# A change to a kernel

A Trainium2 kernel in raw Bass. Each change is traced through the code before it is run; then its result is given, and at the end why.

## The inputs

From the reference program:

~~~python
D_MODEL = 1024
BATCH = 1
SEQ = 512
DEPTH = 1
GRID_W = 64
CTX_LEN = 256
FF_HALF = 2816
F_GROUPS = 4
F_GROUP_DIM = 128
F_WIDTH = F_GROUPS * F_GROUP_DIM
M_HEADS = 4
M_HEAD_DIM = 256
M_WIDTH = M_HEADS * M_HEAD_DIM
CONV_K = 3
CHUNK = 128
N_ADA = 9
EPS = 1e-6
COL_F = 0
COL_Q = COL_F + F_WIDTH
COL_K = COL_Q + M_WIDTH
COL_V = COL_K + M_WIDTH
COL_O = COL_V + M_WIDTH
COL_GATES = COL_O + M_WIDTH
COL_BR = COL_GATES + 4 * M_HEADS
IN_WIDTH = COL_BR + 2 * D_MODEL
DN_HEADS = 8
DN_HEAD_DIM = 128
DN_DIM = DN_HEADS * DN_HEAD_DIM
DN_CHUNK = 64
CONV_WIDTH = 4
SGU_GROUPS = 8
SGU_GROUP_DIM = 128
SGU_DIM = SGU_GROUPS * SGU_GROUP_DIM
SGU_CHUNK = 128
N_GROUPS = 4
EXPERTS_PER_GROUP = 4
N_EXPERTS = N_GROUPS * EXPERTS_PER_GROUP
TOP_K_IN_GROUP = 2
EXPERT_FF = 256
DEEPNORM_ALPHA = (2.0 * DEPTH) ** 0.25
DEEPNORM_BETA = (8.0 * DEPTH) ** -0.25
LN_EPS = 1e-5
NORM_EPS = 1e-6
PROJ_SIZES = (3 * DN_DIM, DN_DIM, DN_HEADS, DN_HEADS, 2 * SGU_DIM, D_MODEL, D_MODEL)
def setup_inputs(seed=0):
    out = dict(first_inputs(seed))
    for name, value in second_inputs(seed + 1).items():
        if name != "x":
            out[name + "_2"] = value
    return out
def setup_inputs(seed=0):
    import zlib
    import numpy as np
    out = dict(_drawn_inputs(seed))
    spreads = {}
    factors = {'conv_b': 36.957,
     'head_g': 2.782,
     'sgu_ln_g_2': 5.486,
     'sgu_ln_b_2': 30.532,
     'router_group_b_2': 6.702,
     'router_expert_b_2': 29.398,
     'ln2_b_2': 2.851,
     'dn_norm_g_2': 2.803,
     'spatial_b_2': 2.76}
    for name, (base, spread) in spreads.items():
        noise = np.random.default_rng([zlib.crc32(name.encode()), seed]).standard_normal(out[name].shape)
        drawn = base * np.exp(spread * noise) if base else spread * noise
        out[name] = __import__('jax').numpy.asarray(drawn.astype(out[name].dtype))
    for name, factor in factors.items():
        out[name] = (out[name] * factor).astype(out[name].dtype)
    return out
~~~

## The kernel

This version passes the check below. Parts that the changes do not touch are left out, as marked.

~~~python
import numpy as np
import concourse.bass as bass
from concourse import mybir
F32 = mybir.dt.float32
F32R = mybir.dt.float32r
ALU = mybir.AluOpType
ACT = mybir.ActivationFunctionType
ds = bass.ds
P = 128
D = 1024
KT = D // P
T = 512
TC = 256
# ... lines 14 to 17 left out
MH = 4
DH = 256
NCH = T // P
NCC = TC // P
DNH = 8
NE = 16
# ... lines 24 to 26 left out
NBLK = 7
NSTAT = 4
EPG = NE // 4
NSTEP = NBLK * EPG
REC = D + 8
RING_RAW, RING_W = 6, 6
# ... lines 33 to 39 left out
TMP = CONST + 4608
MAIN = TMP + 5 * W * 4 + 1024
# ... lines 42 to 46 left out
PARAM_AT = {}
# ... lines 48 to 58 left out
START = {}
# ... lines 60 to 66 left out
class Stage:
    def __init__(self, e, name):
        self.e, self.nc, self.name, self.used = e, e.nc, name, []
    def sem(self, name):
        s = self.nc.alloc_semaphore(f"{self.name}_{name}")
        self.used.append(s)
        return s
# ... lines 74 to 83 left out
def slots(eng, a, b, body, straight=False):
    at = 0
    for name, n, _ in STREAM:
        lo, hi = max(a, at), min(b, at + n)
# ... lines 88 to 103 left out
    sp, e.loaded_upto = (e.loaded_upto, min(upto + 2, NSLOTS)), max(e.loaded_upto, min(upto + 2, NSLOTS))
# ... lines 105 to 135 left out
def pe_feature_major(e, p, kt, ntile, xh, xl, ctx, between=None, ready=None):
    done = None
    order = [(n, k) for k in range(kt) for n in range(ntile)] if ready is not None else \
        [(n, k) for n in range(ntile) for k in range(kt)]
    for n, k in order:
# ... lines 141 to 145 left out
        done = three_pass(e, e.bank[2 * p + n][:, :], e.whi[p][:, at:at + P], e.wlo[p][:, at:at + P],
                          xh[:, k, 0:T], xl[:, k, 0:T], k == 0, k == kt - 1)
    if ctx:
        for n in range(ntile):
            for k in range(kt):
                at = (n * kt + k) * P
                done = three_pass(e, e.bank[4 + p][:, n * TC:(n + 1) * TC], e.whi[p][:, at:at + P],
                                  e.wlo[p][:, at:at + P], xh[:, k, T:W], xl[:, k, T:W], k == 0, k == kt - 1)
    return done
def pe_token_major(e, p, ncol, xh, xl, ctx):
    done = None
    for t in range(NCH + (NCC if ctx else 0)):
        bank = e.bank[2 * p + t // 2] if t < NCH else e.bank[4 + p]
        out = bank[:, (t % 2) * ncol:(t % 2 + 1) * ncol]
        for k in range(KT):
            col = slice(k * ncol, (k + 1) * ncol)
            tok = slice(t * P, (t + 1) * P)
            e.nc.tensor.matmul(out, xh[:, k, tok], e.whi[p][:, col], start=k == 0, stop=False)
            e.nc.tensor.matmul(out, xh[:, k, tok], e.wlo[p][:, col], start=False, stop=False)
            done = e.nc.tensor.matmul(out, xl[:, k, tok], e.whi[p][:, col], start=False, stop=k == KT - 1)
# ... lines 166 to 174 left out
        self.e, self.st = e, Stage(e, "cond")
# ... lines 176 to 180 left out
        self.used, self.parted, self.turned, self.mixed, self.chain = (
            self.st.sem(n) for n in ("used", "parted", "turned", "mixed", "chain"))
# ... lines 183 to 201 left out
        e, V = self.e, self.e.nc.vector
# ... lines 203 to 249 left out
def prologue(e):
    st = Stage(e, "ada")
# ... lines 252 to 257 left out
    params_in, x_in, used, parted, turned, silu, ones_set, consts_set, chain = (
        st.sem(n) for n in ("params_in", "x_in", "used", "parted", "turned", "silu", "ones_set", "consts_set", "chain"))
# ... lines 260 to 323 left out
        st.sem(n) for n in ("squared", "summed", "mean_ready", "std_ready", "rstd_ready"))
# ... lines 325 to 376 left out
        self.e, self.st, self.w, self.y, self.uh, self.ul = e, Stage(e, name), w, y, uh, ul
        self.acc, self.post, self.pre, self.store = acc, post, pre, store
# ... lines 379 to 481 left out
def ffn(e, name, up, down, w, htiles, uh, ul, y, hid_at, front=None, late_load=None, cond=None):
    st = Stage(e, name)
# ... lines 484 to 493 left out
    with nc.Block() as block:
# ... lines 495 to 515 left out
        def _(pe):
            if front is not None:
                front.pe(pe)
            for half in range(2):
# ... lines 520 to 537 left out
                d0, d1 = START[f"{down}{half}"]
# ... lines 539 to 673 left out
        for st in r.stages:
            st.close()
def project_1(e, uh, ul, K, Q, V, XF, bias_tok, front, rows):
    st = Stage(e, "proj")
# ... lines 678 to 688 left out
    with nc.Block() as block:
# ... lines 690 to 702 left out
        def _(pe):
# ... lines 704 to 718 left out
            x0, x1 = START["wxf"]
# ... lines 720 to 756 left out
        def _(dve):
            front.dve(dve)
            def conv(w, conv_at, m0):
                def body(nm, i, p, g, ih, gh):
                    dve.wait_ge(e.acc_free, g + 1)
                    for n in range(2):
# ... lines 763 to 771 left out
                        for c, _ in parts_of(w):
                            lo, hi = c.start, c.stop
# ... lines 774 to 777 left out
                        for c, _ in parts_of(w):
                            lo, hi = c.start, c.stop
# ... lines 780 to 802 left out
            x0, x1 = START["wxf"]
# ... lines 804 to 818 left out
class ScanRows:
    def __init__(self, e, GR, LF, B, RM, ZERO, MP, GC, AE):
        self.e, self.st = e, Stage(e, "rows")
# ... lines 822 to 837 left out
    def link(self, dve, ins):
        self.linked += 1
        ins.then_inc(self.chain, 1)
        dve.wait_ge(self.chain, self.linked)
    def dve_gates(self, dve):
        nc, R, link = self.e.nc, 36, self.link
# ... lines 844 to 847 left out
        nc, R, link = self.e.nc, 36, self.link
# ... lines 849 to 861 left out
        nc, link, walk = self.e.nc, self.link, self.walk
# ... lines 863 to 874 left out
    def dve_rows(self, dve):
        B, RM = self.B, self.RM
        self.e.nc.vector.scalar_tensor_tensor(B[:, :], B[:, :], -1.0, RM[:, :], ALU.mult, ALU.subtract
                                              ).then_inc(self.rows_ready, 1)
# ... lines 879 to 881 left out
        for m, (rows, bank, at) in enumerate(((self.LF, 6, 0), (self.B, 6, n * R), (self.GR, 7, 0))):
# ... lines 883 to 894 left out
def scan(e, Q, K, V, C, S, HT, RM, LF, GC, AE, DEC, SEL, MASK, tnum_at):
    st = Stage(e, "scan")
# ... lines 897 to 907 left out
    W1, WM = (st.sb(n, [P, MH, P], TMP + m * 2048) for m, n in enumerate(("w1", "wm")))
# ... lines 909 to 912 left out
    sel_in, zeroed, dec_psum, dec_ready, turned, kept, bc_done, w1_done, wm_done, sw_done, kw_done, num_done, inter_done, aged, upd_done,         c_done, t_done, rd_done, h_first, h_scaled, h_again, chain = (
# ... lines 914 to 927 left out
    with nc.Block() as block:
# ... lines 929 to 934 left out
        def _(pe):
            def turn(n):
                kind, c, m = turns[n]
# ... lines 938 to 1003 left out
        def _(act):
            def keep(n):
                kind, c, m = turns[n]
# ... lines 1007 to 1082 left out
        def _(dve):
            done = [0]
            def link(ins):
                done[0] += 1
                ins.then_inc(chain, 1)
                dve.wait_ge(chain, done[0])
# ... lines 1089 to 1153 left out
class TurnGate:
    def __init__(self, e, name, x, heads, rstd, gain, gate, oh, ol, factor=None):
        self.e, self.st, self.heads, self.wide, self.factor = e, Stage(e, name), heads, D // heads, factor
# ... lines 1157 to 1161 left out
        self.chain, self.ms_ready, self.sd_ready, self.scaled, self.turned, self.v_ready, self.hi_ready, self.lo_ready = (
            self.st.sem(n) for n in ("chain", "ms_ready", "sd_ready", "scaled", "turned", "v_ready", "hi_ready",
                                     "lo_ready"))
    def dve_norm(self, dve):
        nc, done = self.e.nc, [0]
        def link(ins):
            done[0] += 1
            ins.then_inc(self.chain, 1)
            dve.wait_ge(self.chain, done[0])
# ... lines 1171 to 1180 left out
        ins = nc.vector.tensor_tensor(self.ms[:, :], self.ms[:, :], self.mv[:, :, 1], ALU.add)
        if f is not None:
            link(ins)
            link(nc.vector.tensor_tensor(self.ms[:, :], self.ms[:, :], f, ALU.mult))
            ins = nc.vector.tensor_tensor(self.ms[:, :], self.ms[:, :], f, ALU.mult)
# ... lines 1186 to 1228 left out
    st = Stage(e, "four")
# ... lines 1230 to 1235 left out
        st.sem(n) for n in ("const_in", "ab_psum", "ab_ready", "y_psum", "y_ready", "hi_ready", "lo_ready", "u_in"))
# ... lines 1237 to 1319 left out
    st = Stage(e, seg + "_s")
# ... lines 1321 to 1355 left out
    st = Stage(e, seg)
# ... lines 1357 to 1385 left out
class DeltaRows:
    def __init__(self, e, GR, R, SEL, COL, GL, at):
        self.e, self.st, self.GR, self.R, self.SEL, self.COL, self.GL = e, Stage(e, "drows"), GR, R, SEL, COL, GL
# ... lines 1389 to 1391 left out
        self.sel_in, self.x_ready, self.abs_ready, self.exp_ready, self.ln_ready, self.beta_ready, self.g_ready, \
            self.kd_pre, self.rows_ready, self.col_psum, self.col_ready, self.gl_ready, self.chain = (
                self.st.sem(n) for n in ("sel_in", "x_ready", "abs_ready", "exp_ready", "ln_ready", "beta_ready",
# ... lines 1395 to 1398 left out
    def act_rows(self, act):
        nc, e, R, x, t1, t2, H = self.e.nc, self.e, self.R, self.x, self.t1, self.t2, DNH
        db, al = PARAM_AT["dt_bias"], PARAM_AT["a_log"]
# ... lines 1402 to 1417 left out
    def dve_rows(self, dve):
        nc, R, x, t1, zero = self.e.nc, self.R, self.x, self.t1, self.zero
        done = [0]
        def link(ins):
            done[0] += 1
            ins.then_inc(self.chain, 1)
            dve.wait_ge(self.chain, done[0])
        dve.wait_ge(self.sel_in, 16)
        link(nc.vector.memset(zero[:, :], 0.0))
        dve.wait_ge(self.ln_ready, 1)
        link(nc.vector.scalar_tensor_tensor(x[:, :], x[:, :], 0.0, t1[:, :], ALU.max, ALU.add))
        link(nc.vector.tensor_scalar(x[:, :], x[:, :], self.ea[:, 0:1], -1.0, ALU.mult, ALU.mult))
        for c in range(NCH):
            cc = slice(c * P, (c + 1) * P)
            last = nc.vector.tensor_tensor_scan(R[:, 0, cc], zero[:, cc], x[:, cc], 0.0, ALU.add, ALU.add)
        last.then_inc(self.g_ready, 1)
        dve.wait_ge(self.g_ready, 1)
        for c in range(NCH):
            cc = slice(c * P, (c + 1) * P)
            last = nc.vector.tensor_scalar(x[:, cc], R[:, 0, cc], R[:, 0, (c + 1) * P - 1:(c + 1) * P], -1.0,
                                           ALU.subtract, ALU.mult)
        last.then_inc(self.kd_pre, 1)
# ... lines 1440 to 1460 left out
def project_2(e, xh, xl, QF, KF, KT_, VT, GR, RQ, CN, CK, front, rows, at):
    st = Stage(e, "proj2")
# ... lines 1463 to 1467 left out
    con_done, tap_done, silu_done, spilled, turned, kept, squared, r2_done, rr_done, chain = (
        st.sem(n) for n in ("con_done", "tap_done", "silu_done", "spilled", "turned", "kept", "squared", "r2_done",
# ... lines 1470 to 1480 left out
    with nc.Block() as block:
# ... lines 1482 to 1570 left out
        def _(dve):
            front.dve(dve)
            done = [0]
            def link(ins):
                done[0] += 1
                ins.then_inc(chain, 1)
                dve.wait_ge(chain, done[0])
# ... lines 1578 to 1593 left out
            def columns():
# ... lines 1595 to 1597 left out
                nc.vector.reciprocal(R2[:, :, :], R2[:, :, :]).then_inc(r2_done, 1)
# ... lines 1599 to 1618 left out
def delta(e, QF, KF, KT_, VT, R, SEL, COL, CN, CK, GL, LMASK, DMASK, area):
    st = Stage(e, "delta")
# ... lines 1621 to 1629 left out
    N, X, XT = ([halves(f"{n}{r}") for r in range(2)] for n in ("n", "x", "xt"))
# ... lines 1631 to 1633 left out
    EA, EB = half("ea"), half("eb")
# ... lines 1635 to 1637 left out
    s = {n: st.sem(n) for n in names}
# ... lines 1639 to 1656 left out
    with nc.Block() as block:
# ... lines 1658 to 1663 left out
        def _(pe):
# ... lines 1665 to 1685 left out
            def first_turn(c, x):
                wait(pe, "x1", 2 * c + x + 1)
# ... lines 1688 to 1787 left out
        def _(act):
            def decay(c, x):
                wait(act, "dec", 2 * c + x + 1)
                nc.scalar.activation(EA[:, :], EA[:, :], ACT.Exp)
                nc.scalar.activation(EB[:, :], EB[:, :], ACT.Exp, scale=-1.0).then_inc(s["dec_exp"], 1)
# ... lines 1793 to 1801 left out
            def turn(c, m, x):
                wait(act, "t_psum", tstep(c, m, x) + 1)
                wait(act, "xy_psum", step(c, m, x) + 1)
                nc.scalar.activation(X[c % 2][x][:, :], e.bank[x][:, :], ACT.Copy).then_inc(s["x_ready"], 1)
# ... lines 1806 to 1849 left out
        def _(pool):
# ... lines 1851 to 1858 left out
            def lowest(c, x):
# ... lines 1860 to 1862 left out
                nc.gpsimd.tensor_tensor(four(X[c % 2][x]), four(N[c % 2][x]), mask(0), ALU.mult).then_inc(s["l0"], 1)
# ... lines 1864 to 1890 left out
        def _(dve):
# ... lines 1892 to 1914 left out
            def unit(c, x):
                wait(dve, "l0", 2 * c + x + 1)
                nc.vector.scalar_tensor_tensor(four(X[c % 2][x]), four(X[c % 2][x]), -1.0,
                                               e.ident[:, :].unsqueeze(1).to_broadcast([P, 4, P]),
                                               ALU.mult, ALU.add).then_inc(s["x1"], 1)
# ... lines 1920 to 1964 left out
def sgu_project(e, xh, xl, VT, LNP, UG):
    st = Stage(e, "sguv")
# ... lines 1967 to 1969 left out
    rs = st.sb("rs", [P, NCH], TMP + 320)
    nrm = [st.sb(f"nrm{r}", [P, D], TMP + 1024 + r * D * 4) for r in range(2)]
    ln_in, gelu_done, var_ready, std_ready, chain = (st.sem(n) for n in ("ln_in", "gelu_done", "var_ready", "std_ready",
# ... lines 1973 to 1976 left out
    with nc.Block() as block:
# ... lines 1978 to 1996 left out
        def _(act):
# ... lines 1998 to 2006 left out
            nc.scalar.activation(rs[:, :], mv[:, :, 1], ACT.Sqrt, bias=e.eps[:, 1:2]).then_inc(std_ready, 1)
# ... lines 2008 to 2014 left out
        def _(dve):
            done = [0]
            def link(ins):
                done[0] += 1
                ins.then_inc(chain, 1)
                dve.wait_ge(chain, done[0])
# ... lines 2021 to 2037 left out
class Spatial:
    def __init__(self, e, VT, UG, WS, SB, gh, gl):
        self.e, self.st = e, Stage(e, "spat")
# ... lines 2041 to 2045 left out
        self.ws_in, self.w_ready, self.mixed, self.t_ready, self.v_ready, self.hi_ready, self.lo_ready = (
            self.st.sem(n) for n in ("ws_in", "w_ready", "mixed", "t_ready", "v_ready", "hi_ready", "lo_ready"))
# ... lines 2048 to 2093 left out
class OutRows:
    def __init__(self, e, yh, yl, X, XR, LN1, at):
        self.e, self.st, self.yh, self.yl, self.ready = e, Stage(e, "late"), yh, yl, None
        self.X, self.XR, self.LN1 = X, XR, LN1
        self.a, self.b = START["w_out2"]
        sb = self.st.sb
        self.hi, self.lo = (sb(n, [P, 2, T], TMP + 8192 + m * 4096, F32R) for m, n in enumerate(("xth", "xtl")))
# ... lines 2101 to 2104 left out
        self.sd, self.rs = sb("sd", [P, NCH], at + 5920), sb("rs", [P, NCH], at + 5952)
        self.MC = sb("mc", [P, NCH, 32], at + 5984)
        self.res_in, self.rw_in, self.ln_in, self.res_turned, self.res_rows, self.rwh_ready, self.rwl_ready, \
            self.gw_ready, self.const_psum, self.turned, self.hi_ready, self.lo_ready, self.routed, self.mv_ready, \
            self.sd_ready, self.chain, self.half_row, self.row_ready = (self.st.sem(n) for n in (
# ... lines 2110 to 2120 left out
    def sp_second(self, sp):
        self.ready(sp, KT - 1)
        sp.dma_start(self.LN1[:, :], self.e.dram["ln1_rows"]).then_inc(self.ln_in, 16)
# ... lines 2124 to 2144 left out
    def pe(self, pe):
        nc, e = self.e.nc, self.e
        def product(p, t, k):
            out = e.bank[2 * p + t // 2][:, (t % 2) * 256:(t % 2 + 1) * 256]
            col, tok = slice(k * 256, (k + 1) * 256), slice(t * P, (t + 1) * P)
# ... lines 2150 to 2163 left out
        def route(i):
# ... lines 2165 to 2167 left out
            for t in range(NCH):
                out, tok = e.bank[6][:, (NCH * i + t) * 32:(NCH * i + t + 1) * 32], slice(t * P, (t + 1) * P)
# ... lines 2170 to 2221 left out
    def dve_slots(self, dve):
# ... lines 2223 to 2232 left out
        for i in range(self.b - self.a):
# ... lines 2234 to 2238 left out
            for t in range(NCH):
                last = nc.vector.tensor_tensor(self.X[:, t, cols], self.X[:, t, cols],
# ... lines 2241 to 2243 left out
            for t in range(NCH):
                last = nc.vector.bn_stats(self.stats[:, t, i, :], self.X[:, t, cols])
# ... lines 2246 to 2250 left out
    def link(self, dve, ins):
        self.linked += 1
        ins.then_inc(self.chain, 1)
        dve.wait_ge(self.chain, self.linked)
    def dve_low(self, dve, i):
        if i:
            dve.wait_ge(self.routed, i)
        for n in range(2):
            dve.wait_ge(self.hi_ready, 2 * i + n + 1)
# ... lines 2260 to 2266 stand in the diff
        each = lambda x: x.unsqueeze(2).to_broadcast([P, NCH, 32])
        dve.wait_ge(self.const_psum, 1)
        link(nc.vector.tensor_copy(self.CC[:, 0, :], e.bank[7][:, 0:32]))
        link(nc.vector.tensor_tensor(self.CC[:, 1, :], e.bank[7][:, 32:64], self.RB[:, :], ALU.add))
        dve.wait_ge(self.mv_ready, 1)
# ... lines 2272 to 2293 stand in the diff
        self.tok, self.dest, self.gsel = tok, dest, gsel
        off = [TMP + 4096]
        def small(n, *dims):
            t = self.st.sb(n, [P] + list(dims), off[0])
            off[0] += (int(np.prod(dims)) * 4 + 31) // 32 * 32
            return t
        self.PRI, self.BASE0 = small("pri", 4), small("base0", 4)
        self.LG, self.EX, self.M1, self.EQ, self.MG, self.IN, self.TM, self.MA, self.MB, self.M2, self.ED, self.SM, \
            self.GP, self.W1, self.W2, self.CI = (small(n, NCH, c) for n, c in (
# ... lines 2303 to 2317 stand in the diff
        sp.dma_start(self.BASE0[:, :], d["group_base"]).then_inc(self.const_in, 16)
        sp.dma_start(self.TRI[:, :], d["before"]).then_inc(self.const_in, 16)
        sp.dma_start(self.tok[:, :, D:REC], d["rec_tail"]).then_inc(self.const_in, 16)
    def pe_count(self, pe):
        nc, e = self.e.nc, self.e
# ... lines 2323 to 2329 stand in the diff
        act.wait_ge(self.e1_pre, 1)
        nc.scalar.activation(self.EX[:, :, :], self.TM[:, :, :], ACT.Exp).then_inc(self.e1_ready, 1)
    def act_second(self, act):
        act.wait_ge(self.e2_pre, 1)
        self.e.nc.scalar.activation(self.ED[:, :, :], self.SM[:, :, :], ACT.Exp).then_inc(self.e2_ready, 1)
    def pool(self, pool, xs, scattered):
        nc = self.e.nc
        pool.wait_ge(self.dest_ready, 1)
        pool.wait_ge(self.rec_ready, 1)
        for t in range(NCH):
            pool.wait_ge(self.late.row_ready, t + 1)
            nc.gpsimd.indirect_dma_start(out=xs, out_offset=bass.IndirectOffsetOnAxis(ap=self.dest[:, t:t + 1], axis=0),
                                         in_=self.tok[:, t, :], in_offset=None).then_inc(scattered, 16)
    def dve(self, dve):
        e, nc = self.e, self.e.nc
        done = [0]
        V = nc.vector
        AX = mybir.AxisListType.X
        def link(ins):
            done[0] += 1
            ins.then_inc(self.chain, 1)
            dve.wait_ge(self.chain, done[0])
        def wide(x, n=4):
            return x.to_broadcast([P, NCH, n])
        def every(x):
            return x[:, 0, :].unsqueeze(1).to_broadcast([P, NCH, 4])
        EQ, MG, MA, MB, M1, M2, IN, TM, GP, EX, ED, SM, W1, W2, CI, LG = (
            self.EQ, self.MG, self.MA, self.MB, self.M1, self.M2, self.IN, self.TM, self.GP, self.EX, self.ED, self.SM,
            self.W1, self.W2, self.CI, self.LG)
        pri = self.PRI[:, :].unsqueeze(1).to_broadcast([P, NCH, 4])
        def first_max(out, logits, top, last_sem=None):
            link(V.tensor_tensor(EQ[:, :, :], logits, wide(top[:, :, :]), ALU.is_equal))
            link(V.tensor_tensor(EQ[:, :, :], EQ[:, :, :], pri, ALU.mult))
            link(V.tensor_reduce(M2[:, :, :], EQ[:, :, :], AX, ALU.max))
            if last_sem is None:
                link(V.tensor_tensor(out[:, :, :], EQ[:, :, :], wide(M2[:, :, :]), ALU.is_equal))
            else:
# ... lines 2367 to 2434 stand in the diff
    I32, U32 = mybir.dt.int32, mybir.dt.uint32
    tok = st.sb("tok", [P, NCH, REC], MAIN + 81920)
    XB = [st.sb(f"xb{r}", [P, REC], MAIN + 98432 + r * REC * 4) for r in range(2)]
    raw = [st.sb(f"raw{r}", [P, 2048], MAIN + 32768 + r * 8192) for r in range(RING_RAW)]
    w_at = [BASE, BASE + 16384, BASE + 32768, MAIN, MAIN + 114944, MAIN + 81920]
    wh = [st.sb(f"wh{r}", [P, 2048], w_at[r], F32R) for r in range(RING_W)]
    wl = [st.sb(f"wl{r}", [P, 2048], w_at[r] + 8192, F32R) for r in range(RING_W)]
    xsh = [st.sb(f"xsh{r}", [P, KT, P], MAIN + 16384 + r * 4096, F32R) for r in range(2)]
# ... lines 2443 to 2447 left out
    dest = st.sb("dest", [P, NCH], MAIN + 139520, U32)
    gsel = st.sb("gsel", [P, 3], MAIN + 139552, I32)
# ... lines 2450 to 2452 left out
    rs = [st.sb(f"rs{r}", [P, 1], MAIN + 139840 + r * 32) for r in range(2)]
    sd = [st.sb(f"sd{r}", [P, 1], MAIN + 139904 + r * 32) for r in range(2)]
    route = Grouping(e, late, tok, dest, gsel)
    landed = [st.sem(f"landed{r}") for r in range(RING_RAW)]
    xb_in = [st.sem(f"xb_in{r}") for r in range(2)]
    out_done = [st.sem(f"out_done{r}") for r in range(2)]
    init_done, scattered, lnp_in, hi_done, lo_done, pe_slot, silu_done, gate_done, pe_turn, hh_done, hl_done, \
        x_turn, xh_done, xs_ready, evac_done, stat_done, mv_done, sd_done, rs_done, rows_done, gain_done, y_done = (
            st.sem(n) for n in ("init_done", "scattered", "lnp_in", "hi_done", "lo_done", "pe_slot",
# ... lines 2462 to 2465 left out
    for x in range(NSTEP):
        order += [("A", x), ("B", x)] + ([("D", x - 1)] if x else [])
    order.append(("D", NSTEP - 1))
    slot = {key: s for s, key in enumerate(order)}
    def lo_ready(eng, s):
        eng.wait_ge(lo_done, s + 1)
    sp_span, pool_span = feed_ahead(e, late.b)
    with nc.Block() as block:
        @block.sync
        def _(sp):
            products_sp(e, sp, lead, (sp_span[0], late.a + 1))
            late.sp_first(sp)
            feed_sp(e, sp, (late.a + 1, sp_span[1]))
            late.sp_second(sp)
            route.sp(sp)
            sp.dma_start(e.dram["xs"], e.dram["moe_init"]).then_inc(init_done, 16)
            group = [None] * 3
            for s, (kind, x) in enumerate(order):
                b, j = x // EPG, 3 * (x % EPG) + "ABD".index(kind)
                if s == RING_RAW:
                    sp.wait_ge(scattered, 16 * NCH)
# ... lines 2487 to 2496 stand in the diff
                    sp.wait_ge(late.res_rows, 2 * NCH)
                if s == 12:
                    sp.dma_start(LNP[:, :], e.dram["ln2_rows"]).then_inc(lnp_in, 16)
                if b < NSTAT:
# ... lines 2501 to 2510 stand in the diff
        def _(pool):
            feed_pool(e, pool, pool_span)
            def deliver(b):
                r = b % 2
                pool.wait_ge(y_done, b + 1)
                pool.wait_ge(rows_done, b + 1)
                nc.gpsimd.indirect_dma_start(out=e.dram["out"], out_offset=bass.IndirectOffsetOnAxis(
                    ap=rows[r][:, :], axis=0), in_=Y[r][:, :], in_offset=None).then_inc(out_done[r], 16)
            pool.wait_ge(init_done, 16)
            route.pool(pool, e.dram["xs"], scattered)
            for b in range(NBLK):
                deliver(b)
        @block.tensor
        def _(pe):
            products_pe(e, pe, lead)
            late.pe(pe)
            route.pe_count(pe)
            def turn_block(b):
                pe.wait_ge(xb_in[b % 2], 16 * (b // 2) + 16)
# ... lines 2530 to 2559 left out
            def down(x):
# ... lines 2561 to 2563 left out
                if j == 0 and b:
                    pe.wait_ge(evac_done, b)
# ... lines 2566 to 2588 left out
        def _(act):
            products_act(e, act, lead)
            late.act(act)
            def hi(s):
                act.wait_ge(landed[s % RING_RAW], 16 * (s // RING_RAW) + 16)
                if s >= RING_W:
                    act.wait_ge(pe_slot, s - RING_W + 1)
                nc.scalar.activation(wh[s % RING_W][:, :], raw[s % RING_RAW][:, :], ACT.Copy).then_inc(hi_done, 1)
            def x_hi(b):
                act.wait_ge(x_turn, b + 1)
                if b >= 2:
                    act.wait_ge(pe_slot, slot["B", EPG * (b - 1) - 1] + 1)
                for n in range(2):
                    last = nc.scalar.activation(xsh[b % 2][:, 4 * n:4 * n + 4, :],
                                                e.bank[6 + n][:, :].rearrange("p (k t) -> p k t", t=P), ACT.Copy)
                last.then_inc(xh_done, 1)
            def silu(x):
                act.wait_ge(pe_slot, slot["B", x] + 1)
# ... lines 2607 to 2609 left out
            def hidden(x):
                act.wait_ge(pe_turn, x + 1)
                if x >= 2:
                    act.wait_ge(pe_slot, slot["D", x - 2] + 1)
# ... lines 2614 to 2618 left out
            route.act_logits(act)
            act.wait_ge(e.slot_done, late.b)
            for s in range(4):
                hi(s)
                if s == 1:
                    route.act_second(act)
            act.wait_ge(late.row_ready, NCH)
            hi(4)
            x_hi(0)
# ... lines 2628 to 2633 stand in the diff
                    hi(slot["A", x + 2])
                if x < NSTEP:
# ... lines 2636 to 2647 stand in the diff
            products_dve(e, dve, lead)
            late.dve_slots(dve)
            route.dve(dve)
            def lo(s):
                dve.wait_ge(hi_done, s + 1)
                nc.vector.tensor_tensor(wl[s % RING_W][:, :], raw[s % RING_RAW][:, :], wh[s % RING_W][:, :].bitcast(F32),
                                        ALU.subtract).then_inc(lo_done, 1)
            def x_lo(b):
                dve.wait_ge(xh_done, b + 1)
                for n in range(2):
                    last = nc.vector.tensor_tensor(xsl[b % 2][:, 4 * n:4 * n + 4, :],
                                                   e.bank[6 + n][:, :].rearrange("p (k t) -> p k t", t=P),
                                                   xsh[b % 2][:, 4 * n:4 * n + 4, :].bitcast(F32), ALU.subtract)
                last.then_inc(xs_ready, 1)
            def gate(x):
                b, j = x // EPG, x % EPG
                dve.wait_ge(silu_done, x + 1)
                dve.wait_ge(xb_in[b % 2], 16 * (b // 2) + 16)
                if x >= 2:
                    dve.wait_ge(pe_turn, x - 1)
                nc.vector.scalar_tensor_tensor(h[x % 2][:, :], sil[x % 2][:, :], XB[b % 2][:, D + j:D + j + 1],
                                               e.bank[x % 2][:, EFF:2 * EFF], ALU.mult, ALU.mult).then_inc(gate_done, 1)
            def hidden_lo(x):
                dve.wait_ge(hh_done, x + 1)
                nc.vector.tensor_tensor(hl[x % 2][:, :], e.bank[2 + x % 2][:, 0:EFF], hh[x % 2][:, :].bitcast(F32),
                                        ALU.subtract).then_inc(hl_done, 1)
            def evacuate(b):
                r = b % 2
                dve.wait_ge(pe_slot, slot["D", EPG * b + EPG - 1] + 1)
# ... lines 2677 to 2682 left out
                last.then_inc(evac_done, 1)
                nc.vector.tensor_copy(rows[r][:, :], XB[r][:, D + 4:D + 5]).then_inc(rows_done, 1)
            def normalise(b):
                r = b % 2
                dve.wait_ge(evac_done, b + 1)
# ... lines 2688 to 2692 left out
            def centre(b):
                r = b % 2
                dve.wait_ge(sd_done, b + 1)
                nc.vector.reciprocal(rs[r][:, :], sd[r][:, :]).then_inc(rs_done, 1)
                dve.wait_ge(rs_done, b + 1)
                dve.wait_ge(mv_done, b + 1)
                if b == 0:
                    dve.wait_ge(lnp_in, 16)
                nc.vector.scalar_tensor_tensor(Y[r][:, :], Y[r][:, :], mv[r][:, 0:1], LNP[:, 0:D], ALU.subtract, ALU.mult
                                               ).then_inc(gain_done, 1)
# ... lines 2703 to 2716 stand in the diff
                    gate(x)
                if x % EPG == 0 and x:
# ... lines 2719 to 2731 stand in the diff
        for stage in r.stages:
            stage.close()
    late.st.close()
    route.st.close()
    st.close()
def layout_stream(w, kt, ntile, order=None):
    k, n = w.shape
    v = w.reshape(k // P, P, n // P, P).transpose(2, 1, 0, 3)
# ... lines 2740 to 2758 left out
def layout_inputs(i):
    g = {n: np.asarray(v) for n, v in i.items()}
    dram = {}
# ... lines 2762 to 2765 left out
    xf, q, k, v, o, gt, gf, gm = np.split(w_in, np.cumsum([512, 1024, 1024, 1024, 1024, 16, 1024]), axis=1)
# ... lines 2767 to 2804 left out
        dram[n] = layout_stream(m, KT, 2)
# ... lines 2806 to 2847 left out
    tok, ch = np.kron(dft(T // 64), dft(64)), dft(P)
# ... lines 2849 to 2855 left out
    e.nc, e.dram, e.cleared = nc, dram, []
# ... lines 2857 to 2869 left out
    e.ident, e.ones, e.mean_ones = (resident(n, [P, P]) for n in ("ident", "ones", "mean_ones"))
    e.one_col, e.eps = resident("one_col", [P, 1]), resident("eps", [P, 2])
    e.bank = [nc.alloc_psum_tensor(f"bank{b}", [P, 512], F32) for b in range(8)]
# ... lines 2873 to 2876 left out
def program(nc, dram):
# ... lines 2878 to 2889 left out
    K, V, Q = at("K", [P, KT, W], 74752), at("V", [P, NCH + NCC, D + MH], 99328), at("Q", [P, KT, T], 124032)
# ... lines 2891 to 2941 left out
    back_in = [back.sem(f"in{k}") for k in range(4)]
# ... lines 2943 to 2966 left out
    X, XR, LN1 = at("X2", [P, NCH, D], 114944), at("XR2", [P, KT, T], 65536), at("LN1", [P, 2 * D], 106688)
    late = OutRows(e, yh, yl, X, XR, LN1, MAIN + 131328)
    mixed, late.ready = product_gate_split(e, "w_sgu", gh, gl, GS, GD, yh, yl,
                                           ready=lambda pe, k: pe.wait_ge(space.lo_ready, k + 1),
                                           pe_last=late.pe_first, act_last=late.act_first)
# ... lines 2972 to 2978 left out
    dram = {n[:-5]: nc.dram_tensor(n, a.shape, F32, kind="ExternalInput").ap() for n, a in arrays.items()}
    for n, shape in INTERNAL:
        dram[n] = nc.dram_tensor(f"{n}_scratch", shape, F32, kind="Internal").ap()
# ... lines 2982 to 2985 left out
~~~

## The check

Each version is built for the chip and then run in the instruction-level simulator with its race detector on. The run must end, and the outputs must be finite and agree with the reference within bounds. A version can fail by a data race, a semaphore race, a deadlock, NaN or inf, wrong values, a read of memory that it has not written, or a refusal by the build. The simulator fills memory that was never written with NaN and refuses most reads of bytes that still belong to an earlier tile.

## Change 1, to the kernel above

~~~diff
--- before.py
+++ after.py
@@ -2260,7 +2260,7 @@
             self.e.nc.vector.scalar_tensor_tensor(self.lo[:, n, :], self.e.bank[4 + n][:, :], self.gain(i, n),
                                                   self.hi[:, n, :].bitcast(F32), ALU.mult, ALU.subtract
                                                   ).then_inc(self.lo_ready, 1)
-    def dve_logits(self, dve, LG):
+    def dve_logits(self, dve, LG, tok):
         nc, e = self.e.nc, self.e
         link = lambda ins: self.link(dve, ins)
         wide = lambda m: self.CC[:, m:m + 1, :].to_broadcast([P, NCH, 32])
@@ -2272,22 +2272,24 @@
         link(nc.vector.tensor_tensor(self.MC[:, :, :], wide(0), each(self.mv[:, :, 0]), ALU.mult))
         dve.wait_ge(self.sd_ready, 1)
         link(nc.vector.reciprocal(self.rs[:, :], self.sd[:, :]))
+        self.dve_rows_first(dve, tok, (0, 1, 2))
         dve.wait_ge(self.routed, 4)
         link(nc.vector.tensor_reduce(LG[:, :, :], e.bank[6][:, :].rearrange("p (i t c) -> p t c i", i=4, c=32),
                                      mybir.AxisListType.X, ALU.add))
         link(nc.vector.tensor_tensor(LG[:, :, :], LG[:, :, :], self.MC[:, :, :], ALU.subtract))
         link(nc.vector.tensor_tensor(LG[:, :, :], LG[:, :, :], each(self.rs[:, :]), ALU.mult))
         link(nc.vector.tensor_tensor(LG[:, :, :], LG[:, :, :], wide(1), ALU.add))
-    def dve_rows(self, dve, tok, ts):
+    def dve_rows_first(self, dve, tok, ts):
         nc = self.e.nc
         dve.wait_ge(self.ln_in, 16)
         for t in ts:
             nc.vector.scalar_tensor_tensor(tok[:, t, 0:D], self.X[:, t, :], self.mv[:, t, 0:1], self.LN1[:, 0:D],
                                            ALU.subtract, ALU.mult).then_inc(self.half_row, 1)
-        for t in ts:
+    def dve_rows_second(self, dve, tok):
+        for t in range(NCH):
             dve.wait_ge(self.half_row, t + 1)
-            nc.vector.scalar_tensor_tensor(tok[:, t, 0:D], tok[:, t, 0:D], self.rs[:, t:t + 1], self.LN1[:, D:2 * D],
-                                           ALU.mult, ALU.add).then_inc(self.row_ready, 1)
+            self.e.nc.vector.scalar_tensor_tensor(tok[:, t, 0:D], tok[:, t, 0:D], self.rs[:, t:t + 1],
+                                                  self.LN1[:, D:2 * D], ALU.mult, ALU.add).then_inc(self.row_ready, 1)
 class Grouping:
     def __init__(self, e, late, tok, dest, gsel):
         self.e, self.st, self.late = e, Stage(e, "route"), late
@@ -2303,15 +2305,17 @@
                 ("lg", 32), ("ex", 4), ("m1", 1), ("eq", 4), ("mg", 4), ("in", 4), ("tm", 4), ("ma", 4), ("mb", 4),
                 ("m2", 1), ("ed", 1), ("sm", 1), ("gp", 1), ("w1", 1), ("w2", 1), ("ci", 4)))
         self.TRI = self.st.sb("tri", [P, P], MAIN + 140032)
-        self.CNT, self.PRE, self.PM, self.NT = (small(n, NCH, 4) for n in ("cnt", "pre", "pm", "nt"))
-        self.RK, self.D0, self.D1, self.LT, self.DF = (small(n, NCH, 1) for n in ("rk", "d0", "d1", "lt", "df"))
-        self.X1, self.X2, self.EE, self.EB, self.B1 = (small(n, 1, 4) for n in ("x1", "x2", "ee", "eb", "b1"))
+        self.PM, self.GT, self.IG = small("pm", NCH, 4), small("gt", NCH, 4), small("ig", NCH, 4 * EPG)
+        self.D1 = small("d1", NCH, 1)
+        self.NT, self.X1, self.X2, self.EE, self.EB, self.C0, self.DB = (
+            small(n, 1, 4) for n in ("nt", "x1", "x2", "ee", "eb", "c0", "db"))
         self.LE, self.GB = small("le", 3, 3), small("gb", 3, 1)
         assert off[0] <= TMP + 8192
         self.const_in, self.e1_pre, self.e1_ready, self.e2_pre, self.e2_ready, self.mg_ready, self.count_psum, \
-            self.dest_ready, self.rec_ready, self.chain = (
+            self.dest_ready, self.rec_ready, self.gsel_ready, self.chain = (
                 self.st.sem(n) for n in ("const_in", "e1_pre", "e1_ready", "e2_pre", "e2_ready", "mg_ready", "count_psum",
-                                         "dest_ready", "rec_ready", "chain"))
+                                         "dest_ready", "rec_ready", "gsel_ready", "chain"))
+        self.late_chain = self.st.sem("late_chain")
     def sp(self, sp):
         d = self.e.dram
         sp.dma_start(self.PRI[:, :], d["priority"]).then_inc(self.const_in, 16)
@@ -2323,7 +2327,11 @@
         pe.wait_ge(self.mg_ready, 1)
         pe.wait_ge(self.const_in, 64)
         mg = self.MG[:, :, :].rearrange("p t g -> p (t g)")
-        nc.tensor.matmul(e.bank[4][:, 0:16], self.TRI[:, :], mg, start=True, stop=True)
+        nc.tensor.matmul(e.bank[4][:, 0:16], self.TRI[:, :], mg, start=True, stop=False)
+        for t in range(NCH - 1):
+            nc.tensor.matmul(e.bank[4][:, 4 * t + 4:16], e.ones[:, :],
+                             self.MG[:, t, :].unsqueeze(1).to_broadcast([P, NCH - 1 - t, 4]),
+                             start=False, stop=t == NCH - 2)
         nc.tensor.matmul(e.bank[5][:, 0:16], e.ones[:, :], mg, start=True, stop=True).then_inc(self.count_psum, 1)
     def act_logits(self, act):
         nc = self.e.nc
@@ -2367,68 +2375,63 @@
                 V.tensor_tensor(out[:, :, :], EQ[:, :, :], wide(M2[:, :, :]), ALU.is_equal).then_inc(last_sem, 1)
                 dve.wait_ge(last_sem, 1)
         dve.wait_ge(self.const_in, 64)
-        self.late.dve_logits(dve, LG)
+        V.tensor_scalar(self.C0[:, 0, :], self.BASE0[:, :], -1.0, 384.0, ALU.mult, ALU.add)
+        V.memset(self.EB[:, :, :], 0.0)
+        self.late.dve_logits(dve, LG, self.tok)
         lg = LG[:, :, 0:4]
         link(V.tensor_reduce(M1[:, :, :], lg, AX, ALU.max))
         V.tensor_tensor(TM[:, :, :], lg, wide(M1[:, :, :]), ALU.subtract).then_inc(self.e1_pre, 1)
         first_max(MG, lg, M1, self.mg_ready)
-        self.late.dve_rows(dve, self.tok, (0, 1))
-        dve.wait_ge(self.e1_ready, 1)
-        link(V.tensor_reduce(GP[:, :, :], EX[:, :, :], AX, ALU.add))
-        for n in range(4):
-            sub = LG[:, :, 4 + EPG * n:4 + EPG * (n + 1)]
-            link(V.tensor_tensor(TM[:, :, :] if n else IN[:, :, :], sub, wide(MG[:, :, n:n + 1]), ALU.mult))
-            if n:
-                link(V.tensor_tensor(IN[:, :, :], IN[:, :, :], TM[:, :, :], ALU.add))
+        ig = self.IG[:, :, :].rearrange("p t (g x) -> p t g x", g=4)
+        link(V.tensor_tensor(ig, LG[:, :, 4:4 + 4 * EPG].rearrange("p t (g x) -> p t g x", g=4),
+                             MG[:, :, :].unsqueeze(3).to_broadcast([P, NCH, 4, EPG]), ALU.mult))
+        link(V.tensor_reduce(IN[:, :, :], self.IG[:, :, :].rearrange("p t (g x) -> p t x g", g=4), AX, ALU.add))
         link(V.tensor_reduce(M1[:, :, :], IN[:, :, :], AX, ALU.max))
         first_max(MA, IN[:, :, :], M1)
         link(V.scalar_tensor_tensor(IN[:, :, :], MA[:, :, :], -BIG, IN[:, :, :], ALU.mult, ALU.add))
         link(V.tensor_reduce(W2[:, :, :], IN[:, :, :], AX, ALU.max))
+        V.tensor_tensor(SM[:, :, :], W2[:, :, :], M1[:, :, :], ALU.subtract).then_inc(self.e2_pre, 1)
         first_max(MB, IN[:, :, :], W2)
-        V.tensor_tensor(SM[:, :, :], W2[:, :, :], M1[:, :, :], ALU.subtract).then_inc(self.e2_pre, 1)
-        self.late.dve_rows(dve, self.tok, (2, 3))
+        self.late.dve_rows_first(dve, self.tok, (3,))
         dve.wait_ge(self.count_psum, 1)
         rank = e.bank[4][:, 0:16].rearrange("p (t g) -> p t g", g=4)
-        link(V.tensor_copy(self.CNT[:, :, :], e.bank[5][:, 0:16].rearrange("p (t g) -> p t g", g=4)))
-        V.memset(self.PRE[:, 0, :], 0.0)
-        link(V.tensor_copy(self.PRE[:, 1, :], self.CNT[:, 0, :]))
-        for t in range(2, NCH):
-            link(V.tensor_tensor(self.PRE[:, t, :], self.PRE[:, t - 1, :], self.CNT[:, t - 1, :], ALU.add))
-        V.tensor_tensor(self.NT[:, 0, :], self.PRE[:, NCH - 1, :], self.CNT[:, NCH - 1, :], ALU.add)
-        link(V.tensor_tensor(self.PM[:, :, :], rank, self.PRE[:, :, :], ALU.add))
+        counts = e.bank[5][:, 0:16].rearrange("p (t g) -> p g t", g=4)
+        link(V.tensor_reduce(self.NT[:, 0, :], counts, AX, ALU.add))
+        link(V.tensor_scalar(self.X1[:, :, :], self.NT[:, :, :], 128.5, None, ALU.is_gt))
+        link(V.scalar_tensor_tensor(self.X2[:, :, :], self.NT[:, :, :], 256.5, self.X1[:, :, :], ALU.is_gt, ALU.add))
+        link(V.scalar_tensor_tensor(self.X1[:, :, :], self.NT[:, :, :], 384.5, self.X2[:, :, :], ALU.is_gt, ALU.add))
+        link(V.tensor_copy(self.EB[:, 0, 1:4], self.X1[:, 0, 0:3]))
+        link(V.tensor_tensor(self.EE[:, 0, 2:4], self.EB[:, 0, 2:4], self.X1[:, 0, 0:2], ALU.add))
+        V.tensor_copy(self.EB[:, 0, 2:3], self.EE[:, 0, 2:3])
+        link(V.tensor_tensor(self.EB[:, 0, 3:4], self.EE[:, 0, 3:4], self.X1[:, 0, 0:1], ALU.add))
+        link(V.scalar_tensor_tensor(self.DB[:, :, :], self.EB[:, :, :], 128.0, self.C0[:, :, :], ALU.mult, ALU.add))
+        V.tensor_tensor(self.PM[:, :, :], rank, self.BASE0[:, :].unsqueeze(1).to_broadcast([P, NCH, 4]), ALU.add)
+        link(V.scalar_tensor_tensor(self.GT[:, :, :], rank, 127.5, every(self.DB), ALU.is_gt, ALU.mult))
+        link(V.tensor_tensor(self.PM[:, :, :], self.PM[:, :, :], self.GT[:, :, :], ALU.add))
         link(V.tensor_tensor(self.PM[:, :, :], self.PM[:, :, :], MG[:, :, :], ALU.mult))
-        V.tensor_reduce(self.RK[:, :, :], self.PM[:, :, :], AX, ALU.add)
-        link(V.tensor_scalar(self.X1[:, :, :], self.NT[:, 0:1, :], 128.5, None, ALU.is_gt))
-        link(V.scalar_tensor_tensor(self.X2[:, :, :], self.NT[:, 0:1, :], 256.5, self.X1[:, :, :], ALU.is_gt, ALU.add))
-        link(V.scalar_tensor_tensor(self.X1[:, :, :], self.NT[:, 0:1, :], 384.5, self.X2[:, :, :], ALU.is_gt, ALU.add))
-        link(V.tensor_copy(self.EE[:, 0, 0:1], self.X1[:, 0, 0:1]))
-        for g in range(1, 4):
-            link(V.tensor_tensor(self.EE[:, 0, g:g + 1], self.EE[:, 0, g - 1:g], self.X1[:, 0, g:g + 1], ALU.add))
-        link(V.tensor_tensor(self.EB[:, :, :], self.EE[:, :, :], self.X1[:, :, :], ALU.subtract))
+        link(V.tensor_reduce(self.D1[:, :, :], self.PM[:, :, :], AX, ALU.add))
+        V.tensor_copy(self.dest[:, :], self.D1[:, :, 0]).then_inc(self.dest_ready, 1)
+        dve.wait_ge(self.e1_ready, 1)
+        link(V.tensor_reduce(GP[:, :, :], EX[:, :, :], AX, ALU.add))
+        dve.wait_ge(self.e2_ready, 1)
+        link(V.scalar_tensor_tensor(W1[:, :, :], ED[:, :, :], 1.0, GP[:, :, :], ALU.add, ALU.mult))
+        link(V.reciprocal(W1[:, :, :], W1[:, :, :]))
+        link(V.tensor_tensor(TM[:, :, :], MB[:, :, :], wide(ED[:, :, :]), ALU.mult))
+        link(V.tensor_tensor(CI[:, :, :], MA[:, :, :], TM[:, :, :], ALU.add))
+        V.tensor_tensor(self.tok[:, :, D:D + 4], CI[:, :, :], wide(W1[:, :, :]), ALU.mult).then_inc(self.rec_ready, 1)
+        self.late.dve_rows_second(dve, self.tok)
+    def dve_groups(self, dve):
+        V, done = self.e.nc.vector, [0]
+        def link(ins):
+            done[0] += 1
+            ins.then_inc(self.late_chain, 1)
+            dve.wait_ge(self.late_chain, done[0])
+        link(V.tensor_tensor(self.EE[:, :, :], self.EB[:, :, :], self.X1[:, :, :], ALU.add))
         for b in range(3):
             last = V.tensor_scalar(self.LE[:, b, :], self.EE[:, 0, 0:3], b + 0.5, None, ALU.is_lt)
         link(last)
-        link(V.tensor_reduce(self.GB[:, :, :], self.LE[:, :, :], AX, ALU.add))
-        V.tensor_copy(self.gsel[:, :], self.GB[:, :, 0])
-        link(V.tensor_scalar(self.B1[:, :, :], self.EB[:, :, :], 128.0, 384.0, ALU.mult, ALU.add))
-        link(V.tensor_tensor(self.PM[:, :, :], MG[:, :, :], every(self.B1), ALU.mult))
-        link(V.tensor_reduce(self.D1[:, :, :], self.PM[:, :, :], AX, ALU.add))
-        link(V.tensor_tensor(self.PM[:, :, :], MG[:, :, :], self.BASE0[:, :].unsqueeze(1).to_broadcast([P, NCH, 4]),
-                             ALU.mult))
-        link(V.tensor_reduce(self.D0[:, :, :], self.PM[:, :, :], AX, ALU.add))
-        V.tensor_scalar(self.LT[:, :, :], self.RK[:, :, :], 127.5, None, ALU.is_lt)
-        link(V.tensor_tensor(self.DF[:, :, :], self.D0[:, :, :], self.D1[:, :, :], ALU.subtract))
-        link(V.tensor_tensor(self.DF[:, :, :], self.DF[:, :, :], self.LT[:, :, :], ALU.mult))
-        link(V.tensor_tensor(self.D1[:, :, :], self.D1[:, :, :], self.RK[:, :, :], ALU.add))
-        link(V.tensor_tensor(self.D1[:, :, :], self.D1[:, :, :], self.DF[:, :, :], ALU.add))
-        V.tensor_copy(self.dest[:, :], self.D1[:, :, 0]).then_inc(self.dest_ready, 1)
-        dve.wait_ge(self.e2_ready, 1)
-        link(V.scalar_tensor_tensor(W1[:, :, :], ED[:, :, :], 1.0, GP[:, :, :], ALU.add, ALU.mult))
-        link(V.reciprocal(W1[:, :, :], W1[:, :, :]))
-        link(V.tensor_tensor(W2[:, :, :], W1[:, :, :], ED[:, :, :], ALU.mult))
-        link(V.tensor_tensor(CI[:, :, :], MA[:, :, :], wide(W1[:, :, :]), ALU.mult))
-        link(V.tensor_tensor(TM[:, :, :], MB[:, :, :], wide(W2[:, :, :]), ALU.mult))
-        V.tensor_tensor(self.tok[:, :, D:D + 4], CI[:, :, :], TM[:, :, :], ALU.add).then_inc(self.rec_ready, 1)
+        link(V.tensor_reduce(self.GB[:, :, :], self.LE[:, :, :], mybir.AxisListType.X, ALU.add))
+        V.tensor_copy(self.gsel[:, :], self.GB[:, :, 0]).then_inc(self.gsel_ready, 1)
 def moe(e, lead, late):
     nc = e.nc
     st = Stage(e, "moe")
@@ -2487,10 +2490,6 @@
                     sp.dma_start(XB[0][:, :], e.dram["xs"][0:P, :]).then_inc(xb_in[0], 16)
                 if s == RING_RAW + 2:
                     sp.dma_start(XB[1][:, :], e.dram["xs"][P:2 * P, :]).then_inc(xb_in[1], 16)
-                if kind == "A" and x % EPG == 0 and b >= 2:
-                    sp.wait_ge(evac_done, b - 1)
-                    sp.wait_ge(rows_done, b - 1)
-                    sp.dma_start(XB[b % 2][:, :], e.dram["xs"][b * P:(b + 1) * P, :]).then_inc(xb_in[b % 2], 16)
                 if s >= RING_RAW:
                     lo_ready(sp, s - RING_RAW)
                 elif s == 4:
@@ -2501,10 +2500,15 @@
                     src = e.dram["moe_w"][b * 3 * EPG + j]
                 else:
                     if group[b - NSTAT] is None:
-                        sp.wait_ge(route.dest_ready, 1)
+                        sp.wait_ge(route.gsel_ready, 1)
                         group[b - NSTAT] = sp.value_load(gsel[0:1, b - NSTAT:b - NSTAT + 1], min_val=0, max_val=3)
                     src = e.dram["moe_w"][ds(group[b - NSTAT] * (3 * EPG) + j, 1)].rearrange("a p n -> p (a n)")
                 sp.dma_start(raw[s % RING_RAW][:, :], src).then_inc(landed[s % RING_RAW], 16)
+                if kind == "D" and x % EPG == EPG - 1 and 2 <= b + 1 < NBLK:
+                    sp.wait_ge(evac_done, b)
+                    sp.wait_ge(rows_done, b)
+                    sp.dma_start(XB[(b + 1) % 2][:, :], e.dram["xs"][(b + 1) * P:(b + 2) * P, :]
+                                 ).then_inc(xb_in[(b + 1) % 2], 16)
             for r in range(2):
                 sp.wait_ge(out_done[r], 16 * ((NBLK + 1 - r) // 2))
         @block.gpsimd
@@ -2628,6 +2632,8 @@
             act.wait_ge(scattered, 16 * NCH)
             hi(5)
             for x in range(NSTEP + 1):
+                if x % EPG == EPG - 1 and x // EPG + 1 < NBLK:
+                    x_hi(x // EPG + 1)
                 if x:
                     hidden(x - 1)
                 if 0 < x < NSTEP - 2:
@@ -2636,12 +2642,10 @@
                     silu(x)
                 if x + 2 < NSTEP:
                     hi(slot["B", x + 2])
+                if x + 1 < NSTEP:
+                    hi(slot["D", x + 1])
                 if x % EPG == 1 and x > EPG:
                     root(x // EPG - 1)
-                if x % EPG == EPG - 1 and x // EPG + 1 < NBLK:
-                    x_hi(x // EPG + 1)
-                if x + 1 < NSTEP:
-                    hi(slot["D", x + 1])
             root(NBLK - 1)
         @block.vector
         def _(dve):
@@ -2703,14 +2707,19 @@
                 dve.wait_ge(gain_done, b + 1)
                 nc.vector.scalar_tensor_tensor(Y[r][:, :], Y[r][:, :], rs[r][:, :], LNP[:, D:2 * D], ALU.mult, ALU.add
                                                ).then_inc(y_done, 1)
-            for n in range(4):
+            dve.wait_ge(scattered, 16 * (NCH - 1))
+            for n in range(3):
                 lo(n)
             x_lo(0)
-            for n in range(4, RING_W):
+            for n in range(3, RING_W):
                 lo(n)
             for x in range(NSTEP + 1):
+                if x % EPG == EPG - 1 and x // EPG + 1 < NBLK:
+                    x_lo(x // EPG + 1)
                 if x:
                     hidden_lo(x - 1)
+                if 0 < x < NSTEP:
+                    lo(slot["D", x])
                 if 0 < x < NSTEP - 2:
                     lo(slot["A", x + 2])
                 if x < NSTEP:
@@ -2719,13 +2728,9 @@
                     evacuate(x // EPG - 1)
                 if x + 2 < NSTEP:
                     lo(slot["B", x + 2])
-                if x % EPG == EPG - 1 and x // EPG + 1 < NBLK:
-                    x_lo(x // EPG + 1)
-                if x + 1 < NSTEP:
-                    lo(slot["D", x + 1])
                 if x % EPG == 0 and x:
                     normalise(x // EPG - 1)
-                if x % EPG == 1 and x > EPG:
+                if x % EPG == 2 and x > EPG:
                     centre(x // EPG - 1)
             centre(NBLK - 1)
     for r in lead:
~~~

### Trace

**1. Hunks in order.**
- `dve_logits` gains `tok`. `self.dve_rows_first(dve, tok, (0, 1, 2))` now runs before `routed` 4.
- `dve_rows` splits into a first and a second half, over `half_row` and `row_ready`.
- `Grouping` tiles: CNT, PRE, RK, D0, LT, DF and B1 leave, while GT, IG, C0 and DB enter. New semaphores are `gsel_ready` and `late_chain`.
- `pe_count`: three accumulating matmuls are added on bank 4.
- `dve`: the grouping arithmetic is rewritten and reordered.
- New method `dve_groups` writes EE, LE, GB and `gsel`, and increments `gsel_ready`.
- SP in `moe`: the XB prefetch moves after the last D slot of a block, and the wait before `value_load` becomes `gsel_ready`.
- ACT loop: `x_hi` and `hi(D)` move. DVE loop: a wait on `scattered` 48 is added, and `lo`, `x_lo` and `centre` move.

**2. Space and tiles.** Small tiles: PRI and BASE0 take 64 bytes. The sixteen take 512 + 8*64 + 7*32 = 1248. PM, GT, IG and D1 take 64+64+256+32 = 416, seven [1,4] tiles take 224, and LE and GB take 96. The total is 2048 of 4096 bytes, so the assertion holds. What else holds TMP+4096 upwards when C0 and EB are written early stands in lines left out.

**3. Early rows.** Is tok (MAIN+81920 to 98432) free before `routed` 4? XR2 ends at 65536+16384 = 81920, and LN1 starts at 106688. `dve.wait_ge(self.const_in, 64)` precedes the call, so the `rec_tail` DMA has landed, and that DMA already puts bytes every 4128 across the same range. The rows need X, mv and LN1. `mv_ready` is waited above the call and `ln_in` 16 inside it. `half_row` reaches 3 in the first call and 4 in the second. `dve_rows_second` waits 1, 2, 3, 4, and `rs` was linked earlier. This place holds on the printed lines.

**4. Bank 4 matmuls.** The first covers columns 0:16 with start=True. Trip t=0 writes 4:16 (12 columns, moving [P,3,4]), t=1 writes 8:16, and t=2 writes 12:16 with stop. Only one group has start in the bank, so per the Trainium skill's PSUM page the has_written bits of the quadrants stay set and later matmuls add. Tile 3 gets MG0+MG1+MG2, which is what PRE[3] used to hold. `count_psum` is incremented by the last matmul, and matmuls complete in program order. The values are right.

**5. Block arithmetic.** Let X1 = (a,b,c,d). EB is zeroed, then EB[1:4] = (a,b,c). EE[2:4] = (b+a, c+b), EB[2] = a+b, and EB[3] = c+b+a, the exclusive prefix. The copy into EB[2:3] carries no increment, but the linked instruction behind it on the same strict FIFO queue is waited, and EB[2:3] is read only after that. DB = 128·EB+384−BASE0. PM = rank+BASE0, plus DB where rank > 127.5. The old result was RK+D0 below 128, otherwise RK+B1, which is equal. `every(self.DB)` is [P,4,4]. Each instruction with a PSUM input has one such input.

**6. Expert choice.** ig is [P,4,4,4], and LG[:, :, 4:20] splits into g and x. The reduce over g leaves the one selected group, as the summed loop did. SM is computed from W2 and M1 before `first_max(MB...)`, which writes only EQ, M2 and MB. Does TM get rewritten while ACT reads it? The next TM write follows `dve.wait_ge(self.e1_ready, 1)`. CI·W1 equals the old MA·W1 + MB·W1·ED. This closes as well.

**7. Slot order.** order gives A0=0, B0=1, A1=2, B1=3, D0=4, A2=5; for x≥1, A x = 3x−1, B x = 3x and D x = 3x+4. DVE: the prelude does 0..5, x=0 does B2=6, x=1 does D1=7, A3=8 and B3=9. Last, x=27 does D27=85. ACT: x=0 does 6 and 7, x=1 does 8, 9 and 10. Both stay monotone, so the `hi_done` and `lo_done` counts still name the right slot.

**8. XB prefetch.** For b=1 the load of XB[0] for block 2 follows slot D7=25. It waits `lo_done` up to slot 19 (D5) and `evac_done` 1. DVE does lo(D5) at x=5 and evacuate(0) no later than the early trips of block 1, while x_hi(2) is needed at x=7. No cycle is seen here.

**9. `dve.wait_ge(scattered, 16 * (NCH - 1))`.** Four scatters can raise `scattered` to 64, and the wait is for 48. The Trainium skill's DMA page says increments of several DMAs in flight can fill such a count, so 48 does not prove that the first three landed. Does data depend on it? Slot 5 overwrites tok. `hi(5)` stands behind ACT's wait for 64, and lo(5) behind `hi_done` 6. wl[4] overlies X, and ACT's `row_ready` 4 precedes hi(4). So no data rests on 48, though a detector could object to the wait itself. This stays a possible finding.

**10. `gsel_ready`: who increments it?** The only increment is the last line of `dve_groups`: `V.tensor_copy(self.gsel[:, :], self.GB[:, :, 0]).then_inc(self.gsel_ready, 1)`. Who calls `dve_groups`? `route.dve(dve)` ends with `self.late.dve_rows_second(dve, self.tok)`. The DVE body in `moe` calls `products_dve`, `late.dve_slots` and `route.dve`, then defines its helpers. The changed lines there add the `scattered` wait and move lo, x_lo and centre. No added line anywhere in the diff calls `dve_groups`. Lines left out are unchanged, and the earlier version has no such method, so they cannot hold the call of a version that passed.

**11. Following it.** SP reaches s=47 (A16, b=4, NSTAT=4). `group[0] is None`, so it meets `sp.wait_ge(route.gsel_ready, 1)`. The semaphore stays 0 for ever. SP never loads slot 47 onward. The prefetch of XB for block 4, placed after D15 = slot 49, is never issued. PE's turn_block(4) waits on `xb_in[0]`, and at x=14 ACT waits in `hi(47)` and DVE in `lo(47)` for the slot that SP never loads. Pool waits for `y_done` of later blocks. The run cannot end. `gsel` is never written either, but the wait stands before its read.

**12. Weighing.** The uncalled method leaves a wait with no increment, on every schedule. The partial wait on `scattered` would be met earlier if the detector objects to it, but that is only possible. The arithmetic, the tok writes and the slot orders hold. The forecast is a hang at SP's `gsel_ready` wait, with a semaphore race as the lesser alternative.

Verdict before the run: it deadlocks (chance of passing: 3 in 100).

### Result

The version failed with a semaphore race.

~~~text
SemaphoreRace: DVE (I-20014) waits for semaphore $220 moe_scattered >= 48, which can be met by Pool (I-16747) (incremented it to 16), Pool (I-16751) (incremented it to 32), Pool (I-16755) (incremented it to 48) and also by Pool (I-16751) (incremented it to 32), Pool (I-16755) (incremented it to 48), Pool (I-16759) (incremented it to 64): on hardware the wait may pass after either.
~~~

## Trying a fix

Step 9 names this fault: DVE's wait for `moe_scattered` >= 48 can be met by increments of Pool's scatters including the fourth, I-16759. Only the full total of 64 is unambiguous. Step 10's missing `dve_groups` call is a second printed fault, which SP meets later; both need mending.

~~~diff
--- before.py
+++ after.py
@@ -2708,5 +2708,6 @@
                 nc.vector.scalar_tensor_tensor(Y[r][:, :], Y[r][:, :], rs[r][:, :], LNP[:, D:2 * D], ALU.mult, ALU.add
                                                ).then_inc(y_done, 1)
-            dve.wait_ge(scattered, 16 * (NCH - 1))
+            route.dve_groups(dve)
+            dve.wait_ge(scattered, 16 * NCH)
             for n in range(3):
                 lo(n)
~~~

All four increments are needed for 64, so no other set meets the wait; Pool's four scatters need only work issued before it, so no cycle appears. Calling `dve_groups` before the first `lo` supplies `gsel_ready` while EB and X1 are still intact, and its chain count starts at zero. Remaining risks are the moved `x_hi` against PE's left-out order and the early C0 and EB writes over left-out tiles. Passing seems likely. Chance of passing: 77 in 100.

The patched version passed the check.

The run confirms that the printed kernel with both lines passes the check; it was not run on a chip. The full count cures the race. `route.dve_groups(dve)` was not tested alone, but its place keeps `EB` and `X1` intact. Given up is any overlap of DVE's `lo(0)` to `lo(2)` with the last scatter, an order that no data on the printed lines needs. `x_lo(0)` and all behind it already follow the full count, because SP waits for `16 * NCH` before it loads `XB[0]`. On the printed lines, deleting the wait on `scattered` would be another mend.

## Why change 1 failed

The rule that decides the case: an increment that a wait does not count, but that can fill its count in place of one that it counts, is safe only when it is ordered after the wait or after the increments that it counts. The fourth scatter is ordered after neither. The Trainium skill's DMA page gives the ground: one queue does not order completions. Before the change DVE had no wait on `scattered` here, and the printed waits on it, in SP and ACT, ask for `16 * NCH`.

The second fault's rule: a wait needs an increment that some engine issues, and a method that nothing calls issues none. `gsel_ready` had no other source.

On a chip the count is equally ambiguous, but the printed code rests no data on 48. `wl[5]`, which overlies `tok`, is written behind `hi_done` 6, and ACT waits `16 * NCH` before `hi(5)`. SP waits the full count before reading `xs` into `XB`. For this wait only the checker objects. The missing call would hang a chip run independently.

The trace in hindsight. The forecast was wrong. Step 9 derived the ambiguity of the 48, then left it "a possible finding" because no data rests on it. Step 12 called it "only possible" and ranked the hang first. No dependent access is needed for that finding: the check lists a semaphore race separately from a data race. DVE meets this wait before `lo(0)`, whereas SP stops at `gsel_ready` only at slot 47, so the race is met first.

Steps 10 and 11 found a second fault by reading: `dve_groups` is never called. The patched version calls it and passes; the hang itself was not run.

Step 7 miscounts the end. `order` has 84 entries, 0 to 83, and the formula 3x+4 holds only up to D26 = 82. D27 is appended last as slot 83, not 85. Slots 47 and 49 are right.

To carry over. When a change adds a wait on a semaphore raised by several DMAs that nothing orders, compare the awaited value with the full sum. A partial multiple that different sets of them can reach is a semaphore race to this checker, even if no data depends on it. When a change adds a method that holds a semaphore's only increment, look for its call.
